# A change to a kernel

A Trainium2 kernel in raw Bass. Each change is traced through the code before it is run; then its result is given, and at the end why.

## The inputs

From the reference program:

~~~python
D_MODEL = 1024
BATCH = 1
SEQ = 256
DEPTH = 2
CONV_DIM = 512
CONV_WIDTH = 31
SB_HEADS = 8
SB_HEAD_DIM = 64
SB_DIM = SB_HEADS * SB_HEAD_DIM
SB_BLOCK = 128
GLA_HEADS = 4
GLA_DK = 128
GLA_DV = 128
GLA_KDIM = GLA_HEADS * GLA_DK
GLA_VDIM = GLA_HEADS * GLA_DV
GLA_GATE_RANK = 16
GLA_GATE_TAU = 16.0
GLA_CHUNK = 64
N_BRANCH = 3
IN_SIZES = (2 * CONV_DIM, 3 * SB_DIM, GLA_KDIM, GLA_KDIM, GLA_VDIM, GLA_VDIM, GLA_GATE_RANK, N_BRANCH * D_MODEL)
IN_COLS = 2 * CONV_DIM + 3 * SB_DIM + 2 * GLA_KDIM + 2 * GLA_VDIM + GLA_GATE_RANK + N_BRANCH * D_MODEL
D_FF = 2816
N_EXPERTS = 8
TOP_K = 2
D_FF_EXPERT = 3584
N_ADA = 6
EPS = 1e-6
kernel_name = 'hybrid_gated_conv_stickbreak_gla_moe'
_drawn_inputs = setup_inputs
def setup_inputs(seed: int = 0) -> dict:
    key = jax.random.key(seed)
    ks = iter(jax.random.split(key, 40))
    def nrm(shape, scale):
        return jax.random.normal(next(ks), shape, jnp.float32) * scale
    def gain(shape):
        return 1.0 + nrm(shape, 0.02)
    L = DEPTH
    ND = (DEPTH + 1) // 2
    NM = DEPTH // 2
    return {
        'x': nrm((BATCH, SEQ, D_MODEL), 1.0),
        'c': nrm((BATCH, D_MODEL), 1.0),
        'ada_w': nrm((L, D_MODEL, N_ADA * D_MODEL), 0.5 * D_MODEL ** -0.5),
        'ada_b': nrm((L, N_ADA * D_MODEL), 0.02),
        'mix_pre_g': gain((L, D_MODEL)),
        'mix_post_g': gain((L, D_MODEL)),
        'ffn_pre_g': gain((L, D_MODEL)),
        'ffn_post_g': gain((L, D_MODEL)),
        'w_in': nrm((L, D_MODEL, IN_COLS), D_MODEL ** -0.5),
        'gla_a2': nrm((L, GLA_GATE_RANK, GLA_KDIM), GLA_GATE_RANK ** -0.5),
        'gla_a_b': nrm((L, GLA_KDIM), 0.02),
        'conv_dw': nrm((L, CONV_WIDTH, CONV_DIM), CONV_WIDTH ** -0.5),
        'conv_dw_b': nrm((L, CONV_DIM), 0.02),
        'conv_ln_g': gain((L, CONV_DIM)),
        'conv_ln_b': nrm((L, CONV_DIM), 0.02),
        'gla_norm_g': gain((L, GLA_VDIM)),
        'w_conv_out': nrm((L, CONV_DIM, D_MODEL), CONV_DIM ** -0.5),
        'w_sb_out': nrm((L, SB_DIM, D_MODEL), SB_DIM ** -0.5),
        'w_gla_out': nrm((L, GLA_VDIM, D_MODEL), GLA_VDIM ** -0.5),
        'w_o': nrm((L, D_MODEL, D_MODEL), D_MODEL ** -0.5),
        'ffn_w_gate': nrm((ND, D_MODEL, D_FF), D_MODEL ** -0.5),
        'ffn_w_up': nrm((ND, D_MODEL, D_FF), D_MODEL ** -0.5),
        'ffn_w_down': nrm((ND, D_FF, D_MODEL), D_FF ** -0.5),
        'router_w': nrm((NM, D_MODEL, N_EXPERTS), D_MODEL ** -0.5),
        'moe_w_gate': nrm((NM, N_EXPERTS, D_MODEL, D_FF_EXPERT), D_MODEL ** -0.5),
        'moe_w_up': nrm((NM, N_EXPERTS, D_MODEL, D_FF_EXPERT), D_MODEL ** -0.5),
        'moe_w_down': nrm((NM, N_EXPERTS, D_FF_EXPERT, D_MODEL), D_FF_EXPERT ** -0.5),
    }
def setup_inputs(seed=0):
    import zlib
    import numpy as np
    out = dict(_drawn_inputs(seed))
    spreads = {}
    factors = {'mix_post_g': 2.83,
     'ffn_post_g': 4.062,
     'gla_a_b': 8.0,
     'conv_dw_b': 4.358,
     'conv_ln_g': 3.386,
     'gla_norm_g': 8.0}
    for name, (base, spread) in spreads.items():
        noise = np.random.default_rng([zlib.crc32(name.encode()), seed]).standard_normal(out[name].shape)
        drawn = base * np.exp(spread * noise) if base else spread * noise
        out[name] = __import__('jax').numpy.asarray(drawn.astype(out[name].dtype))
    for name, factor in factors.items():
        out[name] = (out[name] * factor).astype(out[name].dtype)
    return out
~~~

## The kernel

This version passes the check below. Parts that the changes do not touch are left out, as marked.

~~~python
from contextlib import ExitStack
import concourse.bass as bass
import numpy as np
from concourse import mybir
F32 = mybir.dt.float32
F32R = mybir.dt.float32r
I32 = mybir.dt.int32
U32 = mybir.dt.uint32
ALU = mybir.AluOpType
ACT = mybir.ActivationFunctionType
P = 128
D = 1024
T = 256
DEPTH = 2
KC = D // P
# ... lines 16 to 22 left out
N_EXP = 8
D_FFE = 3584
# ... lines 25 to 30 left out
FT = D_FFE // 512
EU = 6 * FT
# ... lines 33 to 80 left out
VECS = {}
# ... lines 82 to 91 left out
A_GATES = A_H + 2048
# ... lines 93 to 95 left out
A_SK = A_SQ + 1024
A_SV = A_SK + 1024
A_GQ = A_SV + 1024
A_GK = A_GQ + 1024
# ... lines 100 to 103 left out
C_ID, C_ONES, C_LNEG, C_NEG = (A_CONST + P * i for i in range(4))
C_RS = A_CONST + 4 * P
C_RT = C_RS + T
C_MOD = C_RT + T
# ... lines 108 to 112 left out
def program(nc, x_t, vecs, glr_w, a2, router, stream, experts, out_t):
    with ExitStack() as ctx:
        def sb(name, shape, dt=F32):
            return ctx.enter_context(nc.sbuf_tensor(name, shape, dt))
        def sem(name):
            return ctx.enter_context(nc.semaphore(name))
# ... lines 119 to 125 left out
        ints = sb("ints", [P, 24], I32)
        bank = [ctx.enter_context(nc.psum_tensor(f"bank{i}", [P, 512], F32)) for i in range(8)]
        WB = bank[0:3]
        Z = bank[3:5]
        O = bank[5:7]
        M = bank[7]
        def area(at, *dims):
            n = int(np.prod(dims))
            v = ar[:, at:at + n]
            if len(dims) == 2:
                return v.rearrange("p (a b) -> p a b", a=dims[0])
            if len(dims) == 3:
                return v.rearrange("p (a b c) -> p a b c", a=dims[0], b=dims[1])
            return v
        def split_area(at, *dims):
            n = int(np.prod(dims))
            if len(dims) == 1:
                return acts[:, at:at + n]
            return acts[:, at:at + n].rearrange("p (a b) -> p a b", a=dims[0])
        def f32(ap):
            return ap.bitcast(F32)
# ... lines 147 to 149 left out
        ada_acc = {(0, 0): area(A_GATES, 2048), (0, 1): area(A_GATES, 2048),
                   (0, 2): area(A_GATES + 2048, 2048), (1, 0): area(A_GATES + 4096, 2048),
                   (1, 1): area(A_GQ, 2048), (1, 2): area(A_GV, 2048)}
# ... lines 153 to 159 left out
        gq, gk, gv, gg = area(A_GQ, 4, T), area(A_GK, 4, T), area(A_GV, 2, 512), area(A_GG, 4, T)
# ... lines 161 to 165 left out
        ket, s_t = area(A_GK, 1024), area(A_GQ, 1024)
        states = [area(A_SQ, 512), area(A_SQ + 512, 512), area(A_ST + 1024, 512)]
        gla_o, gla_sq, gla_rs = area(A_SK, 4, T), area(A_ST, 4, T), area(A_SQ, 4, T)
        ident, ones = area(C_ID, P), area(C_ONES, P)
# ... lines 170 to 174 left out
        def mod(layer, i):
            at = C_MOD + 80 * layer + 8 * i
            return ar[:, at:at + 8]
        SH_M, SC_M, G_M, SH_F, SC_F, G_F, A_M, P_M, A_F, P_F = range(10)
        def vec(layer, name):
            at, n = VECS[name]
            at += C_VEC + V_LAYER * layer
            return ar[:, at:at + n]
# ... lines 183 to 191 left out
        h_tok = area(A_GATES, 2 * D)
        moe_y = area(A_GATES + 2048, KC * T)
        y_e = area(A_GATES + 4096, D)
        silu_e = [area(A_GATES + 5120 + 512 * i, 512) for i in range(2)]
        act_e = [area(A_SQ + 512 * i, 512) for i in range(2)]
        sel, sel_w, sel_t = area(A_SK, T), area(A_SK + 256, T), area(A_SK + 512, T)
        iota, tril = area(A_SK + 768, P), area(A_SK + 896, P)
        logits, top = area(A_GQ, 16), area(A_GQ + 16, 2, 8)
# ... lines 200 to 206 stand in the diff
        router_sb = area(A_GQ + 256, KC, N_EXP)
        index = sb("index", [P, 2, 8], U32)
        xe_hi, xe_lo = split_area(0, KC * P), split_area(1024, KC * P)
        ae_hi = [split_area(4096 + 1024 * b, 512) for b in range(2)]
        ae_lo = [split_area(4096 + 1024 * b + 512, 512) for b in range(2)]
# ... lines 212 to 217 stand in the diff
        hi_written = sem("hi_written")
        lo_written = sem("lo_written")
        released = sem("raw_slot_released")
        consumed = sem("unit_consumed")
        bank_read = [sem(f"bank_read_{i}") for i in range(WBANKS)]
        x_loaded, vec_loaded, lr_loaded = sem("x_loaded"), sem("vectors_loaded"), sem("low_rank_loaded")
# ... lines 224 to 248 left out
        a_split, c_split, s_split = sem("conv_split"), sem("gla_split"), sem("merged_split")
        y_copied, x_updated = sem("y_copied"), sem("x_updated")
        ff_split, down_copied = sem("ffn_split"), sem("ffn_down_copied")
        stored = sem("output_stored")
        conv_taps, scans = sem("conv_taps"), sem("scans")
        htok_turned, htok_copied = sem("h_turned"), sem("h_tok_copied")
# ... lines 255 to 267 stand in the diff
        for u in W_UNITS:
            BANKS[u] = []
            for _ in range({"out": 2, "down": 0}.get(u[0], 1)):
                BANKS[u].append((uses % WBANKS, uses // WBANKS))
                uses += 1
# ... lines 273 to 280 left out
        def moe_unit(step, k, rounds=0):
            n, w = N_UNITS + k, N_W + k
            landed = step * (16 * EU // RAW) + rounds * 16 + 16 * (n // RAW + 1)
            return n % RAW, landed, k % (SPLIT + 1), step * EU + rounds * RAW + w
        def over_steps(eng, body):
            eng.wait_ge(list_ready, 1)
            n = eng.value_load(ints[0:1, 0:1], min_val=0, max_val=3)
# ... lines 288 to 295 stand in the diff
                sp.wait_ge(released, value)
                sp.dma_start(raw[:, n % RAW, :], src).then_inc(loaded[n % RAW], 16)
            for n in range(RAW):
                sp.dma_start(raw[:, n, :], stream[n]).then_inc(loaded[n], 16)
            rounds = (N_UNITS - RAW) // RAW
            with sp.Fori(0, rounds) as r:
                for s in range(RAW):
                    load(s, r * RAW + s + 1, stream[bass.ds(r * RAW + RAW + s, 1), :, :].rearrange(
# ... lines 304 to 317 stand in the diff
            sp.wait_ge(stored, 16)
        @block.gpsimd
        def _(pool):
            pool.dma_start(ar[:, C_VEC:C_VEC + N_VEC], vecs).then_inc(vec_loaded, 16)
            pool.dma_start(x, x_t).then_inc(x_loaded, 16)
# ... lines 323 to 327 left out
            pool.affine_select(ident, ones, [[-1, P]], ALU.is_equal, 0.0, 0, 1).then_inc(consts, 1)
            for layer in range(DEPTH):
# ... lines 330 to 345 left out
                both = area(A_GQ, 8, P)
# ... lines 347 to 351 left out
            pool.iota(iota, [[1, P]], 0, 0, allow_small_or_imprecise_dtypes=True).then_inc(moe_consts, 1)
            pool.iota(iota8, [[1, 8]], 0, 0, allow_small_or_imprecise_dtypes=True).then_inc(moe_consts, 1)
            pool.affine_select(tril, ones, [[1, P]], ALU.is_gt, 0.0, 0, -1).then_inc(moe_consts, 1)
        @block.scalar
        def _(act):
            steps, norms = [0], [0]
            def link(ins):
                steps[0] += 1
                ins.then_inc(act_step, 1)
                act.wait_ge(act_step, steps[0])
            def write_hi(u):
                slot = POS[u] % RAW
                act.wait_ge(loaded[slot], 16 * (POS[u] // RAW + 1))
                if FREED[u]:
                    act.wait_ge(consumed, FREED[u])
                act.activation(w_hi[SLOT[u]], raw[:, slot, :], ACT.Copy).then_inc(hi_written, 1)
            def rsqrt(to, tmp, sums, n, done):
                link(act.activation(tmp, sums, ACT.Ln, bias=eps, scale=1.0 / n))
                act.activation(to, tmp, ACT.Exp, scale=-0.5).then_inc(done, 1)
            def norm(src):
                norms[0] += 1
                act.activation(squares, src, ACT.Square).then_inc(norm_squares, 1)
                act.wait_ge(norm_sum, norms[0])
                rsqrt(rs, rt, M[:, 0:T], D, norm_rs)
            def copy_unit(u, to, func=ACT.Copy, scale=1.0):
                act.wait_ge(consumed, WPOS[u] + 1)
                b = BANKS[u][0][0]
                act.activation(to, two(bank[b]), func, scale=scale).then_inc(bank_read[b], 1)
            neg_b = area(C_DEC, 16)[:, 0:4]
            def evacuate(layer, i, u):
# ... lines 382 to 385 left out
                elif u[0] == "z" and 4 <= i < 10:
                    part, h = divmod(i - 4, 2)
                    to = sv[:, :, 256 * h:256 * h + 256] if part == 2 else (sq, sk)[part][:, 2 * h:2 * h + 2, :]
                    copy_unit(u, to, scale=SB_DH ** -0.5 if part == 0 else 1.0)
                elif u[0] == "z" and 10 <= i < Z_UNITS:
                    part, h = divmod(i - 10, 2)
                    to = gv[:, :, 256 * h:256 * h + 256] if part == 2 else \
                        (gq, gk, None, gg)[part][:, 2 * h:2 * h + 2, :]
                    copy_unit(u, to, scale=GLA_D ** -0.5 if part == 0 else 1.0)
# ... lines 395 to 405 left out
            def stick_ln(layer, hh):
# ... lines 407 to 413 left out
                link(act.activation(e, Z[hh % 2][:, 0:384], ACT.Abs))
                link(act.activation(e, e, ACT.Exp, scale=-1.0))
                act.activation(e, e, ACT.Ln, bias=1.0).then_inc(ln_ready, 1)
            def stick_att(layer, hh):
                act.wait_ge(arg_ready, layer * SB_HEADS + hh + 1)
                act.activation(flat(stick_e[hh % 2]), Z[hh % 2][:, 0:384], ACT.Exp).then_inc(att_ready, 1)
            def log_a(layer, half):
                act.wait_ge(la_ready, 2 * layer + half + 1)
                if half == 0:
                    act.wait_ge(z_ready, SB_HEADS * (layer + 1))
                for k in range(2):
                    h = 2 * half + k
# ... lines 426 to 429 left out
            def hook(layer, i):
                if i == 1:
                    if layer:
                        act.wait_ge(consumed, WPOS[FFN_UNITS[-1]] + 1)
                        for q in range(4):
                            act.activation(y[:, 2 * q:2 * q + 2, :], two(FB[q]), ACT.Copy).then_inc(down_copied, 1)
# ... lines 436 to 441 left out
                    act.activation(neg_b, vec(layer, "gla_a_b"), ACT.Copy, scale=-1.0).then_inc(lr_copied, 1)
                if i == 2:
                    act.wait_ge(lr_ready, layer + 1)
                    act.activation(glr[0:RANK, :], M[0:RANK, 0:T], ACT.Copy).then_inc(lr_copied, 1)
# ... lines 446 to 462 left out
                if i == 24:
                    act.wait_ge(dec_ready, layer + 1)
                    for t in range(2):
                        act.wait_ge(ke_ready, 2 * layer + t + 1)
                        act.activation(ket[:, 512 * t:512 * t + 512], Z[t][:, :], ACT.Copy).then_inc(ke_copied, 1)
                    for t in range(2):
                        act.wait_ge(sc_ready, 2 * layer + t + 1)
                        act.activation(s_t[:, 512 * t:512 * t + 512], O[t][:, :], ACT.Copy).then_inc(sc_copied, 1)
                if i == 26:
                    for t in range(2):
                        act.wait_ge(go_ready, 2 * layer + t + 1)
                        act.activation(gla_o[:, 2 * t:2 * t + 2, :], two(O[t]), ACT.Copy).then_inc(go_copied, 1)
                        act.activation(gla_sq[:, 2 * t:2 * t + 2, :], two(O[t]), ACT.Square).then_inc(go_copied, 1)
                if i == 27:
                    act.wait_ge(gs_ready, 2 * (layer + 1))
                    link(act.activation(gla_sq[:, 0:2, :], two(M), ACT.Ln, bias=eps, scale=1.0 / GLA_D))
                    link(act.activation(gla_sq[:, 2:4, :], two(Z[0]), ACT.Ln, bias=eps, scale=1.0 / GLA_D))
                    act.activation(gla_rs, gla_sq, ACT.Exp, scale=-0.5).then_inc(gr_ready, 1)
                    act.wait_ge(mean_ready, layer + 1)
                    act.activation(rt, Z[1][:, 0:T], ACT.Copy, scale=1.0 / CONV).then_inc(mean_copied, 1)
# ... lines 483 to 485 left out
                if i == 29:
                    act.wait_ge(var_ready, layer + 1)
                    rsqrt(rs, rt, Z[1][:, 0:T], CONV, cv_rs)
# ... lines 489 to 536 left out
            for q in range(4):
                act.wait_ge(htok_turned, q + 1)
                act.activation(h_tok[:, 512 * q:512 * q + 512], (O[0], O[1], M, Z[1])[q][:, :],
                               ACT.Copy).then_inc(htok_copied, 1)
            def moe_hi(step, k, rounds=0):
                slot, landed, s, w = moe_unit(step, k, rounds)
                act.wait_ge(loaded[slot], landed)
                act.wait_ge(consumed, w - SPLIT)
                act.activation(w_hi[s], raw[:, slot, :], ACT.Copy).then_inc(hi_written, 1)
# ... lines 546 to 557 stand in the diff
                            moe_hi(step, 4 + 6 * r + j, q * 2)
                        silu_tile(step, 4 + 6 * r + 1, 1 - r, q * 2)
                        for j in range(4, 6):
# ... lines 561 to 575 stand in the diff
        @block.vector
        def _(dve):
            steps, norms = [0], [0]
            def link(ins):
                steps[0] += 1
                ins.then_inc(dve_step, 1)
                dve.wait_ge(dve_step, steps[0])
            def write_lo(u):
                w = WPOS[u]
                dve.wait_ge(hi_written, w + 1)
                dve.tensor_tensor(w_lo[SLOT[u]], raw[:, POS[u] % RAW, :], f32(w_hi[SLOT[u]]),
                                  ALU.subtract).then_inc(lo_written, 1)
                dve.wait_ge(lo_written, w + 1)
                dve.sem_inc(released, 1)
            def add_ada(u):
# ... lines 591 to 595 left out
                if k == 0:
                    if (layer, g) == (0, 1):
                        dve.wait_ge(ada_reduced, 1)
                    ins = dve.tensor_scalar(acc, w, cond[:, 0:1], None, ALU.mult)
                else:
                    ins = dve.scalar_tensor_tensor(acc, w, cond[:, k:k + 1], acc, ALU.mult, ALU.add)
                ins.then_inc(released, 1)
                dve.wait_ge(released, n + 1)
                if k == KC - 1:
                    dve.sem_inc(ada_summed, 1)
            def finish_mods(layer, g):
                dve.wait_ge(ada_reduced, 3 * layer + g + 1)
                at = C_MOD + 80 * layer + 16 * g
                link(dve.tensor_tensor(ar[:, at:at + 16], M[:, 16 * g:16 * g + 16],
                                       vec(layer, "ada_b")[:, 16 * g:16 * g + 16], ALU.add))
                if g == 0:
                    ins = dve.scalar_tensor_tensor(mod(layer, A_M), mod(layer, SC_M), 1.0,
                                                   vec(layer, "mix_pre_g"), ALU.add, ALU.mult)
                elif g == 1:
                    ins = dve.tensor_tensor(mod(layer, P_M), mod(layer, G_M), vec(layer, "mix_post_g"), ALU.mult)
                else:
                    link(dve.tensor_tensor(mod(layer, P_F), mod(layer, G_F), vec(layer, "ffn_post_g"), ALU.mult))
                    ins = dve.scalar_tensor_tensor(mod(layer, A_F), mod(layer, SC_F), 1.0,
                                                   vec(layer, "ffn_pre_g"), ALU.add, ALU.mult)
                ins.then_inc(mods_ready, 1)
                dve.wait_ge(mods_ready, 3 * layer + g + 1)
            def split(hi, lo, src, done, value):
                link(dve.tensor_copy(hi, src))
                dve.tensor_tensor(lo, src, f32(hi), ALU.subtract).then_inc(done, 1)
                dve.wait_ge(done, value)
            def norm_in(layer, a, b, split_too=True):
                norms[0] += 1
                dve.wait_ge(norm_rs, norms[0])
                link(dve.tensor_tensor(hf, x, bcast(rs, KC), ALU.mult))
                for c in range(KC):
                    ins = dve.tensor_scalar(hf[:, c, :], hf[:, c, :], mod(layer, a)[:, c:c + 1],
                                            mod(layer, b)[:, c:c + 1], ALU.mult, ALU.add)
# ... lines 633 to 637 left out
            def norm_out(src, layer, p, value):
                norms[0] += 1
                dve.wait_ge(norm_rs, norms[0])
                link(dve.tensor_tensor(src, src, bcast(rs, KC), ALU.mult))
                for c in range(KC):
                    ins = dve.scalar_tensor_tensor(x[:, c, :], src[:, c, :], mod(layer, p)[:, c:c + 1],
                                                   x[:, c, :], ALU.mult, ALU.add)
# ... lines 645 to 648 left out
            def glu(layer, h):
                u = ("z", layer, 2 * h + 1, 0)
                wait_read(dve, ("z", layer, 2 * h, 0))
                dve.wait_ge(consumed, WPOS[u] + 1)
                dve.wait_ge(pad_zeroed, layer + 1)
                b, before = BANKS[u][0]
                dve.tensor_tensor(ypad[:, 2 * h:2 * h + 2, TAPS - 1:YW], two(bank[b]), sig,
                                  ALU.mult).then_inc(bank_read[b], 1)
                dve.wait_ge(bank_read[b], before + 1)
            taps_done = {}
            def taps(layer, pair, k0, k1):
                for k in range(k0, min(k1, TAPS)):
                    for c in (2 * pair, 2 * pair + 1):
                        w = vec(layer, "conv_dw")[:, TAPS * c + k:TAPS * c + k + 1]
                        src, acc = ypad[:, c, k:k + T], conv_acc[:, c, :]
                        if k == 0:
                            ins = dve.tensor_scalar(acc, src, w, vec(layer, "conv_dw_b")[:, c:c + 1],
                                                    ALU.mult, ALU.add)
                        else:
                            dve.wait_ge(conv_taps, taps_done[c])
                            ins = dve.scalar_tensor_tensor(acc, src, w, acc, ALU.mult, ALU.add)
# ... lines 670 to 673 left out
            def stick_sp(layer, hh):
# ... lines 675 to 678 left out
                dve.scalar_tensor_tensor(flat(stick_s[hh % 2]), Z[hh % 2][:, 0:384], 0.0,
                                         flat(stick_e[hh % 2]), ALU.max, ALU.add).then_inc(sp_ready, 1)
# ... lines 681 to 683 left out
            def gla_cum(layer):
                dve.wait_ge(soft_ready, layer + 1)
                link(dve.tensor_tensor(cum, cum, gap, ALU.add))
                for h in range(GLA_HEADS):
                    for c in range(4):
                        s = cum[:, h, CH * c:CH * c + CH]
                        ins = dve.tensor_tensor_scan(gap[:, h, CH * c:CH * c + CH], ones[:, 0:CH], s, 0.0,
                                                     ALU.mult, ALU.add)
# ... lines 692 to 695 left out
                dve.tensor_tensor(area(A_SK, 16, CH), c4[:, :, CH - 1:CH].to_broadcast([P, 16, CH]), c4,
                                  ALU.subtract).then_inc(cum_ready, 1)
            def gla_decay(layer):
                dve.wait_ge(exp_ready, 3 * (layer + 1))
                link(dve.tensor_copy(area(C_DEC, 16), area(A_SV, 16, CH)[:, :, CH - 1]))
                link(dve.tensor_tensor(e_in, gq, e_in, ALU.mult))
                link(dve.tensor_tensor(gap, gk, gap, ALU.mult))
                dve.tensor_tensor(e_out, gk, e_out, ALU.mult).then_inc(dec_ready, 1)
            def gla_states(layer):
                for j in range(3):
                    src = (M, Z[0], Z[1])[j]
                    dve.wait_ge(ds_ready, 3 * layer + j + 1)
                    if j == 0:
                        ins = dve.tensor_copy(states[0], src[:, :])
                        link(ins)
                    else:
                        for h in range(GLA_HEADS):
                            c = P * h
                            ins = dve.scalar_tensor_tensor(states[j][:, c:c + P], states[j - 1][:, c:c + P],
                                                           decay[:, h, j:j + 1], src[:, c:c + P],
                                                           ALU.mult, ALU.add)
                            link(ins)
                dve.sem_inc(st_ready, 1)
            def gla_scale(layer):
                dve.wait_ge(gr_ready, layer + 1)
                for h in range(GLA_HEADS):
                    link(dve.scalar_tensor_tensor(gla_o[:, h, :], gla_o[:, h, :],
                                                  vec(layer, "gla_norm_g")[:, h:h + 1], gla_rs[:, h, :],
                                                  ALU.mult, ALU.mult))
            def merge(layer, i, u):
                _, _, b, half = u
                dve.wait_ge(consumed, WPOS[u] + 1)
                if half == 0:
# ... lines 729 to 731 left out
                for j in range(2):
                    q = 2 * half + j
                    bk, before = BANKS[u][j]
                    g = gates[:, 8 * b + 2 * q:8 * b + 2 * q + 2, :]
                    to = merged[:, 2 * q:2 * q + 2, :] if b == 1 else g
                    dve.tensor_tensor(to, two(bank[bk]), g, ALU.mult).then_inc(bank_read[bk], 1)
                    dve.wait_ge(bank_read[bk], before + 1)
                    if b != 1:
                        link(dve.tensor_tensor(merged[:, 2 * q:2 * q + 2, :], merged[:, 2 * q:2 * q + 2, :],
                                               g, ALU.add))
            def hook(layer, i):
# ... lines 743 to 764 left out
                if i == 26:
                    dve.wait_ge(conv_taps, tap_count[0])
                    dve.sem_inc(conv_done, 1)
# ... lines 768 to 773 left out
                if i == 27:
                    gla_scale(layer)
                    dve.wait_ge(mean_copied, layer + 1)
                    dve.tensor_tensor(conv_acc, conv_acc, bcast(rt, 4), ALU.subtract).then_inc(centred, 1)
                if i == 29:
                    dve.wait_ge(centred, layer + 1)
                    dve.wait_ge(cv_rs, layer + 1)
                    dve.tensor_tensor(conv_acc, conv_acc, bcast(rs, 4), ALU.mult).then_inc(cv_scaled, 1)
# ... lines 782 to 784 left out
                if i == 31:
                    dve.wait_ge(gg_silu, layer + 1)
                    link(dve.tensor_tensor(gla_o, gla_o, gg, ALU.mult))
# ... lines 788 to 801 left out
            for layer in range(DEPTH):
# ... lines 803 to 808 left out
                if layer == 0:
                    for i, u in enumerate(FFN_UNITS):
# ... lines 811 to 813 left out
                        if i >= LAG and FFN_UNITS[i - LAG][0] == "up":
# ... lines 815 to 817 left out
                            dve.wait_ge(consumed, WPOS[b] + 1)
                            bk, before = BANKS[b][0]
                            dve.tensor_tensor(prod[t % 2], two(bank[bk]), silu_g[t % 2],
                                              ALU.mult).then_inc(bank_read[bk], 1)
# ... lines 822 to 830 left out
            link(dve.tensor_copy(logits, Z[0][:, 0:16]))
            for t in range(2):
# ... lines 833 to 836 left out
                link(dve.tensor_tensor(prob[:, t, 0:1], top[:, t, 1:2], top[:, t, 0:1], ALU.subtract))
            dve.sem_inc(gap_ready, 1)
            dve.wait_ge(exp_done, 1)
            link(dve.tensor_scalar(prob[:, :, 0], prob[:, :, 1], 1.0, None, ALU.add))
            link(dve.reciprocal(prob[:, :, 0], prob[:, :, 0]))
            link(dve.tensor_tensor(prob[:, :, 1], prob[:, :, 1], prob[:, :, 0], ALU.mult))
            for t in range(2):
                link(dve.tensor_scalar(pick[:, t, :], iota8, index_f[:, t, 0:1], None, ALU.is_equal))
                link(dve.tensor_scalar(pick2[:, t, :], iota8, index_f[:, t, 1:2], None, ALU.is_equal))
                link(dve.tensor_scalar(comb[:, t, :], pick[:, t, :], prob[:, t, 0:1], None, ALU.mult))
                link(dve.scalar_tensor_tensor(comb[:, t, :], pick2[:, t, :], prob[:, t, 1:2],
                                              comb[:, t, :], ALU.mult, ALU.add))
# ... lines 849 to 856 stand in the diff
            for j in range(3):
                link(dve.scalar_tensor_tensor(hits, place8, float(j + 1), over, ALU.is_equal, ALU.mult))
# ... lines 859 to 866 stand in the diff
                dve.tensor_tensor(w_lo[s], raw[:, slot, :], f32(w_hi[s]),
                                  ALU.subtract).then_inc(lo_written, 1)
                dve.wait_ge(lo_written, w + 1)
                dve.sem_inc(released, 1)
            def multiply(step, k, odd, t, rounds=0):
                dve.wait_ge(silu_done, step * FT + t + 1)
                dve.wait_ge(consumed, moe_unit(step, k, rounds)[3] + 1)
                dve.tensor_tensor(act_e[odd], bank[2 * odd + 1][:, :], silu_e[odd],
                                  ALU.mult).then_inc(act_done, 1)
            def split_tile(step, odd, t):
                dve.wait_ge(turned, step * FT + t + 1)
# ... lines 878 to 923 stand in the diff
            norms = [0]
            pe.wait_ge(consts, 5)
            def parts(w, slot):
                return ((w_hi[slot], True), (w_hi[slot], False), (w_lo[slot], True))
            def reduce_mods(layer, g):
# ... lines 929 to 946 left out
            def project(u, hi, lo):
                s = begin(u)
                out = two(bank[BANKS[u][0][0]])
# ... lines 950 to 955 left out
                mm.then_inc(consumed, 1)
            def project_tokens(u, hi, lo):
                s = begin(u)
                out = two(bank[BANKS[u][0][0]])
# ... lines 960 to 965 left out
                mm.then_inc(consumed, 1)
            def project_branch(u, hi, lo):
                s = begin(u)
                for c in range(4):
                    out = two(bank[BANKS[u][c // 2][0]])
# ... lines 971 to 975 left out
                mm.then_inc(consumed, 1)
            def project_down(u):
# ... lines 978 to 989 left out
                mm.then_inc(consumed, 1)
            def stick_z(layer, hh):
# ... lines 992 to 995 left out
                pe.matmul(Z[hh % 2][:, 0:T], k[:, 0:P], q, start=True, stop=False, skip_group_check=True)
                pe.matmul(Z[hh % 2][:, T:T + P], k[:, P:T], q[:, P:T], start=False, stop=False,
                          skip_group_check=True).then_inc(z_ready, 1)
            def stick_sum(layer, hh):
                z, s = Z[hh % 2], flat(stick_s[hh % 2])
# ... lines 1001 to 1023 left out
            def log_a(layer, half):
                if half:
# ... lines 1026 to 1029 left out
                for k in range(2):
                    h = 2 * half + k
# ... lines 1032 to 1034 left out
            def gla_turn(layer):
                pe.wait_ge(dec_ready, layer + 1)
                pe.wait_ge(o_split, 4 * (layer + 1))
                for t in range(2):
                    for h in range(GLA_HEADS):
                        mm = pe.transpose(Z[t][:, P * h:P * h + P], gap[:, h, P * t:P * t + P], ident)
# ... lines 1041 to 1046 left out
            def gla_states(layer):
                pe.wait_ge(ke_copied, 2 * (layer + 1))
                pe.wait_ge(la_read, 8 * (layer + 1))
                for j in range(3):
                    p, t = CH * (j % 2), j // 2
                    for h in range(GLA_HEADS):
                        mm = pe.matmul((M, Z[0], Z[1])[j][:, P * h:P * h + P],
# ... lines 1054 to 1071 left out
            def gla_sums(layer):
                pe.wait_ge(go_copied, 4 * (layer + 1))
                for t in range(2):
                    pe.matmul((M, Z[0])[t][:, :], ones, area(A_ST + 512 * t, 512), start=True,
                              stop=True).then_inc(gs_ready, 1)
            def conv_sums(layer, src, ready, value, done):
                pe.wait_ge(ready, value)
                for c in range(4):
                    mm = pe.matmul(Z[1][:, 0:T], ones, src[:, c, :], start=(c == 0), stop=(c == 3))
# ... lines 1081 to 1156 left out
            for t in range(2):
                for k in range(KC):
                    mm = pe.matmul(Z[0][:, 8 * t:8 * t + 8], hf[:, k, P * t:P * t + P], router_sb[:, k, :],
                                   start=(k == 0), stop=(k == KC - 1))
            mm.then_inc(logits_done, 1)
            for q in range(4):
                t, half = divmod(q, 2)
                for c in range(4):
                    mm = pe.transpose((O[0], O[1], M, Z[1])[q][:, P * c:P * c + P],
                                      hf[:, 4 * half + c, P * t:P * t + P], ident)
                mm.then_inc(htok_turned, 1)
            pe.wait_ge(routed, 1)
            pe.matmul(Z[0][:, 16:24], tril, pick_f[:, 0:8], start=True, stop=True)
            pe.matmul(Z[0][:, 24:32], ones, pick_f[:, 0:8], start=True, stop=False)
            pe.matmul(Z[0][:, 24:32], tril, pick_f[:, 8:16], start=False, stop=True)
# ... lines 1172 to 1177 stand in the diff
                return s
            def gate_up(step, k, b, half, rounds=0):
                s = moe_begin(step, k, rounds)
                for kk in range(4):
                    c = P * (4 * half + kk)
                    for n, (w, high) in enumerate(parts(None, s)):
                        mm = pe.matmul(bank[b][:, :], (xe_hi if high else xe_lo)[:, c:c + P],
                                       w[:, 512 * kk:512 * kk + 512],
                                       start=(half == 0 and kk == 0 and n == 0),
                                       stop=(half == 1 and kk == 3 and n == 2))
                mm.then_inc(consumed, 1)
            def down(step, k, odd, half, t, first=False, last=False, rounds=0):
                if half == 0:
                    pe.wait_ge(ae_split, step * FT + t + 1)
                s = moe_begin(step, k, rounds)
                for f in range(2):
                    c = P * (2 * half + f)
                    for d in range(2):
                        for n, (w, high) in enumerate(parts(None, s)):
                            mm = pe.matmul(bank[5 + d][:, :], (ae_hi if high else ae_lo)[odd][:, c:c + P],
                                           w[:, 1024 * f + 512 * d:1024 * f + 512 * d + 512],
                                           start=(first and half == 0 and f == 0 and n == 0),
                                           stop=(last and half == 1 and f == 1 and n == 2),
                                           skip_group_check=True)
                mm.then_inc(consumed, 1)
            def turn(step, odd, t):
                pe.wait_ge(act_done, step * FT + t + 1)
# ... lines 1205 to 1246 stand in the diff
                    gate_up(step, k + j, 2 * odd, j, rounds)
                for j in range(2):
                    gate_up(step, k + 2 + j, 2 * odd + 1, j, rounds)
# ... lines 1250 to 1258 stand in the diff
                mm = pe.matmul(M[:, 0:T], ones, area(A_SQ, KC, T)[:, c, :], start=(c == 0), stop=(c == KC - 1))
            mm.then_inc(norm_sum, 1)
def lay_out(inputs):
    f = {k: np.asarray(v) for k, v in inputs.items()}
    def channels(v):
        return v.reshape(-1, P).T
# ... lines 1265 to 1294 left out
    experts = np.empty((N_EXP, EU, P, WORDS), np.float32)
    for e in range(N_EXP):
# ... lines 1297 to 1303 left out
        for t in range(FT):
# ... lines 1305 to 1307 left out
        units += downs(FT - 1)
# ... lines 1309 to 1311 left out
    return {
# ... lines 1313 to 1316 left out
        "router": f["router_w"][0].reshape(KC, P, N_EXP).transpose(1, 0, 2),
        "stream": stream,
        "experts": experts.reshape(N_EXP * EU, P, WORDS),
    }
def kernel(**inputs):
# ... lines 1322 to 1332 left out
    return np.ascontiguousarray(result.transpose(1, 0, 2).reshape(D, T).T)[None]
~~~

## The check

Each version is built for the chip and then run in the instruction-level simulator with its race detector on. The run must end, and the outputs must be finite and agree with the reference within bounds. A version can fail by a data race, a semaphore race, a deadlock, NaN or inf, wrong values, a read of memory that it has not written, or a refusal by the build. The simulator fills memory that was never written with NaN and refuses most reads of bytes that still belong to an earlier tile. The race detector takes semaphore waits and drains, with what follows from them, as order. Queue order serves between TensorE's matmuls and transposes, except in the row-tile case below; on another engine it does not order a compute instruction's write after an earlier compute instruction's read, whatever the distance. It also counts as data races, when nothing orders them, two engines on one PSUM bank and 32-partition quadrant, reads included; two matmuls from different row tiles of one tiling mode into one bank and quadrant; and two Pool instructions in which different Q7 cores both read or both write the same 16 partitions, the cores being counted from each operand's start partition. A wait on an engine's compute instruction covers its earlier compute instructions. Most reads of SBUF or PSUM bytes last written under another tensor's name are refused, padding included.

## Change 1, to the kernel above

~~~diff
--- before.py
+++ after.py
@@ -200,7 +200,9 @@
         index_f, iota8 = area(A_GQ + 32, 2, 8), area(A_GQ + 48, 8)
         pick, pick_f = area(A_GQ + 56, 2, 8), area(A_GQ + 56, 16)
         comb, comb_f = area(A_GQ + 72, 2, 8), area(A_GQ + 72, 16)
-        rank, rank2 = area(A_GQ + 88, 16), area(A_GQ + 104, 16)
+        places, chosen, weights = (area(A_GQ + 512 + 32 * i, 2, 16) for i in range(3))
+        places_f, chosen_f, weights_f = (area(A_GQ + 512 + 32 * i, 32) for i in range(3))
+        column_f = area(A_GQ + 608, 12)
         prob, pick2 = area(A_GQ + 120, 2, 2), area(A_GQ + 124, 2, 8)
         over, place8 = area(A_GQ + 140, 8), area(A_GQ + 148, 8)
         list_f, hits = area(A_GQ + 156, 8), area(A_GQ + 164, 8)
@@ -212,6 +214,7 @@
         merged = area(A_H, KC, T)
         def flat(buffer):
             return buffer.rearrange("p a b -> p (a b)")[:, 0:384]
+        SCATTER = (bank[2], bank[3], bank[7], bank[4])
         FB = Z + O
         ADA_TURN = (3, 6, 9)
         loaded = [sem(f"unit_loaded_{i}") for i in range(RAW)]
@@ -255,13 +258,12 @@
         logits_done, gap_ready, exp_done = sem("logits_done"), sem("logit_gap_ready"), sem("router_exp_done")
         routed, counted, list_ready = sem("routed"), sem("tokens_counted"), sem("overflow_list_ready")
         moe_consts = sem("moe_constants_written")
-        sel_ready, sel_turned, selt_copied = (sem("selection_ready"), sem("selection_turned"),
-                                              sem("selection_t_copied"))
+        sel_ready, sel_turned = sem("selection_ready"), sem("selection_turned")
         gathered, xe_hi_done, xe_split = sem("gathered"), sem("expert_input_high"), sem("expert_input_split")
         silu_done, act_done, turned = sem("silu_done"), sem("act_done"), sem("act_turned")
         ae_hi_done, ae_split = sem("act_high"), sem("act_split")
         ye_copied, scattered, moe_added = sem("expert_y_copied"), sem("scattered"), sem("moe_added")
-        moe_finished = sem("moe_finished")
+        sel_zeroed, sel_w_ready = sem("selection_zeroed"), sem("weighted_selection_ready")
         block = ctx.enter_context(nc.Block())
         BANKS = {}
         uses = 0
@@ -288,8 +290,9 @@
             with eng.If(n > 0):
                 with eng.Fori(0, n) as j:
                     expert = eng.value_load(ints[0:1, bass.ds(j + 1, 1)], min_val=0, max_val=N_EXP - 1)
-                    body(j + N_EXP, expert, True)
+                    body(j + N_EXP, expert)
                 eng.nop()
+            return n + N_EXP
         @block.sync
         def _(sp):
             def load(n, value, src):
@@ -304,14 +307,14 @@
                         "a p n -> p (a n)"))
             for n in range(RAW + rounds * RAW, N_UNITS):
                 load(n, n - RAW + 1, stream[n])
-            def expert_step(step, expert, over):
+            def expert_step(step, expert):
                 with sp.Fori(0, EU // RAW) as q:
                     for s in range(RAW):
                         load(N_UNITS + s, step * EU + q * RAW + (N_UNITS + s - RAW + 1),
                              experts[bass.ds(expert * EU + q * RAW + s, 1), :, :].rearrange(
                                  "a p n -> p (a n)"))
             with sp.Fori(0, N_EXP) as g:
-                expert_step(g, g, False)
+                expert_step(g, g)
             over_steps(sp, expert_step)
             sp.wait_ge(x_updated, 2 * DEPTH)
             sp.dma_start(out_t, x).then_inc(stored, 16)
@@ -546,12 +549,13 @@
             def silu_tile(step, k, odd, rounds=0):
                 act.wait_ge(consumed, moe_unit(step, k, rounds)[3] + 1)
                 act.activation(silu_e[odd], bank[2 * odd][:, :], ACT.Silu).then_inc(silu_done, 1)
-            def expert_step(step, expert, over):
-                for k in range(4):
-                    moe_hi(step, k)
+            def expert_step(step, expert):
+                moe_hi(step, 0)
+                moe_hi(step, 1)
+                expert_result(step)
+                moe_hi(step, 2)
+                moe_hi(step, 3)
                 silu_tile(step, 1, 0)
-                act.wait_ge(sel_turned, step + 1)
-                act.activation(sel_t, bank[7][:, 0:T], ACT.Copy).then_inc(selt_copied, 1)
                 with act.Fori(0, (FT - 1) // 2) as q:
                     for r in range(2):
                         for j in range(4):
@@ -561,15 +565,18 @@
                             moe_hi(step, 4 + 6 * r + j, q * 2)
                 for k in (EU - 2, EU - 1):
                     moe_hi(step, k)
-                act.wait_ge(consumed, moe_unit(step, EU - 1)[3] + 1)
+            def expert_result(step):
+                act.wait_ge(sel_turned, step + 1)
+                act.activation(sel_t, bank[7][:, 0:T], ACT.Copy).then_inc(ye_copied, 1)
                 for half in range(2):
                     act.activation(y_e[:, 512 * half:512 * half + 512], bank[5 + half][:, :],
                                    ACT.Copy).then_inc(ye_copied, 1)
             with act.Fori(0, N_EXP) as g:
-                expert_step(g, g, False)
-            over_steps(act, expert_step)
+                expert_step(g, g)
+            n_steps = over_steps(act, expert_step)
+            expert_result(n_steps)
             norms[0] += 1
-            act.wait_ge(moe_finished, 1)
+            act.wait_ge(moe_added, n_steps * 4 + 4)
             act.activation(area(A_SQ, 2048), moe_y, ACT.Square).then_inc(norm_squares, 1)
             act.wait_ge(norm_sum, norms[0])
             rsqrt(rs, rt, M[:, 0:T], D, norm_rs)
@@ -849,8 +856,13 @@
                 link(dve.tensor_tensor(pick[:, t, :], pick[:, t, :], pick2[:, t, :], ALU.add))
             dve.sem_inc(routed, 1)
             dve.wait_ge(counted, 1)
-            link(dve.tensor_copy(rank, Z[0][:, 16:32]))
-            link(dve.tensor_scalar(rank2, rank, float(P), None, ALU.subtract))
+            for t in range(2):
+                r = Z[0][:, 16 + 8 * t:24 + 8 * t]
+                link(dve.tensor_copy(places[:, t, 0:8], r))
+                link(dve.tensor_scalar(places[:, t, 8:16], r, float(P), None, ALU.subtract))
+                for i in range(2):
+                    link(dve.tensor_copy(chosen[:, t, 8 * i:8 * i + 8], pick[:, t, :]))
+                    link(dve.tensor_copy(weights[:, t, 8 * i:8 * i + 8], comb[:, t, :]))
             link(dve.tensor_scalar(over, Z[0][:, 32:40], float(P), None, ALU.is_gt))
             link(dve.tensor_tensor_scan(place8, ones[:, 0:8], over, 0.0, ALU.mult, ALU.add))
             link(dve.tensor_copy(list_f[:, 0:1], place8[:, 7:8]))
@@ -859,8 +871,13 @@
                 link(dve.tensor_tensor(hits, hits, iota8, ALU.mult))
                 link(dve.reduce_sum(list_f[:, j + 1:j + 2], hits, mybir.AxisListType.X))
             link(dve.tensor_copy(ints[:, 0:4], list_f[:, 0:4]))
+            link(dve.tensor_copy(column_f[:, 0:8], iota8))
+            link(dve.memset(column_f[:, 8:12], 0.0))
+            link(dve.tensor_scalar(column_f[:, 8:11], list_f[:, 1:4], float(N_EXP), None, ALU.add))
+            link(dve.tensor_copy(ints[:, 8:20], column_f))
             dve.sem_inc(list_ready, 1)
             link(dve.memset(moe_y, 0.0))
+            dve.memset(sel_w, 0.0).then_inc(sel_zeroed, 1)
             def moe_lo(step, k, rounds=0):
                 slot, _, s, w = moe_unit(step, k, rounds)
                 dve.wait_ge(hi_written, w + 1)
@@ -878,46 +895,51 @@
                 dve.tensor_copy(ae_hi[odd], bank[4][:, :]).then_inc(ae_hi_done, 1)
                 dve.wait_ge(ae_hi_done, step * FT + t + 1)
                 dve.tensor_tensor(ae_lo[odd], bank[4][:, :], f32(ae_hi[odd]), ALU.subtract).then_inc(ae_split, 1)
-            def select(expert, over):
-                ranks = rank2 if over else rank
+            def select(step, to, w, ready):
+                column = dve.value_load(ints[0:1, bass.ds(step + 8, 1)], min_val=0, max_val=15)
                 for t in range(2):
-                    col = bass.ds(expert + 8 * t, 1)
-                    for to, w in ((sel, pick_f), (sel_w, comb_f)):
-                        dve.tensor_scalar(to[:, P * t:P * t + P], iota, ranks[:, col], w[:, col],
-                                          ALU.is_equal, ALU.mult).then_inc(sel_ready, 1)
-            def expert_step(step, expert, over):
-                select(expert, over)
-                for half in range(2):
-                    dve.wait_ge(gathered, step * 2 + half + 1)
-                    src = (bank[7], bank[4])[half]
-                    c = 512 * half
-                    dve.tensor_copy(xe_hi[:, c:c + 512], src[:, :]).then_inc(xe_hi_done, 1)
-                    dve.wait_ge(xe_hi_done, step * 2 + half + 1)
-                    dve.tensor_tensor(xe_lo[:, c:c + 512], src[:, :], f32(xe_hi[:, c:c + 512]),
-                                      ALU.subtract).then_inc(xe_split, 1)
+                    col = bass.ds(column + 16 * t, 1)
+                    dve.tensor_scalar(to[:, P * t:P * t + P], iota, places_f[:, col], w[:, col],
+                                      ALU.is_equal, ALU.mult).then_inc(ready, 1)
+            def split_input(step, half):
+                dve.wait_ge(gathered, step * 2 + half + 1)
+                src = (bank[7], bank[4])[half]
+                c = 512 * half
+                dve.tensor_copy(xe_hi[:, c:c + 512], src[:, :]).then_inc(xe_hi_done, 1)
+                dve.wait_ge(xe_hi_done, step * 2 + half + 1)
+                dve.tensor_tensor(xe_lo[:, c:c + 512], src[:, :], f32(xe_hi[:, c:c + 512]),
+                                  ALU.subtract).then_inc(xe_split, 1)
+            def add_result(step):
+                for p in range(4):
+                    dve.wait_ge(scattered, step * 4 + p + 1)
+                    to = moe_y[:, 512 * p:512 * p + 512]
+                    dve.tensor_tensor(to, to, SCATTER[p][:, :], ALU.add).then_inc(moe_added, 1)
+            def expert_step(step, expert):
                 for k in range(4):
                     moe_lo(step, k)
+                add_result(step)
+                dve.wait_ge(sel_turned, step + 1)
+                select(step, sel_w, weights_f, sel_w_ready)
                 multiply(step, 3, 0, 0)
-                split_tile(step, 0, 0)
                 with dve.Fori(0, (FT - 1) // 2) as q:
                     for r in range(2):
                         t = q * 2 + (1 + r)
-                        for j in range(5):
+                        moe_lo(step, 4 + 6 * r, q * 2)
+                        split_tile(step, r, t - 1)
+                        for j in range(1, 6):
                             moe_lo(step, 4 + 6 * r + j, q * 2)
                         multiply(step, 4 + 6 * r + 3, 1 - r, t, q * 2)
-                        moe_lo(step, 4 + 6 * r + 5, q * 2)
-                        split_tile(step, 1 - r, t)
-                for k in (EU - 2, EU - 1):
-                    moe_lo(step, k)
-                for p in range(4):
-                    dve.wait_ge(scattered, step * 4 + p + 1)
-                    to = moe_y[:, 512 * p:512 * p + 512]
-                    dve.tensor_tensor(to, to, (bank[7], bank[4])[p % 2][:, :], ALU.add).then_inc(moe_added, 1)
+                select(step + 1, sel, chosen_f, sel_ready)
+                split_tile(step, 0, FT - 1)
+                for half in range(2):
+                    moe_lo(step, EU - 2 + half)
+                    split_input(step + 1, half)
+            select(0, sel, chosen_f, sel_ready)
+            for half in range(2):
+                split_input(0, half)
             with dve.Fori(0, N_EXP) as g:
-                expert_step(g, g, False)
-            over_steps(dve, expert_step)
-            link(dve.tensor_copy(list_f[:, 0:1], iota8[:, 0:1]))
-            dve.sem_inc(moe_finished, 1)
+                expert_step(g, g)
+            add_result(over_steps(dve, expert_step))
             norm_out(area(A_GATES + 2048, KC, T), 1, P_F, 2 * DEPTH)
         @block.tensor
         def _(pe):
@@ -1172,6 +1194,7 @@
             pe.matmul(Z[0][:, 32:40], ones, pick_f[:, 0:8], start=True, stop=False)
             pe.matmul(Z[0][:, 32:40], ones, pick_f[:, 8:16], start=False, stop=True).then_inc(counted, 1)
             pe.wait_ge(htok_copied, 4)
+            pe.wait_ge(sel_zeroed, 1)
             def moe_begin(step, k, rounds=0):
                 _, _, s, w = moe_unit(step, k, rounds)
                 pe.wait_ge(lo_written, w + 1)
@@ -1205,42 +1228,51 @@
                 for c in range(4):
                     mm = pe.transpose(bank[4][:, P * c:P * c + P], act_e[odd][:, P * c:P * c + P], ident)
                 mm.then_inc(turned, 1)
-            def expert_step(step, expert, over):
-                pe.wait_ge(sel_ready, step * 4 + 4)
-                for half in range(2):
-                    for c in range(4):
-                        for t in range(2):
-                            at = D * t + P * (4 * half + c)
-                            mm = pe.matmul((bank[7], bank[4])[half][:, P * c:P * c + P],
-                                           h_tok[:, at:at + P], sel[:, P * t:P * t + P],
-                                           start=(t == 0), stop=(t == 1))
-                    mm.then_inc(gathered, 1)
+            def gather(step, half):
+                if half == 0:
+                    pe.wait_ge(sel_ready, step * 2 + 2)
+                for c in range(4):
+                    for t in range(2):
+                        at = D * t + P * (4 * half + c)
+                        mm = pe.matmul((bank[7], bank[4])[half][:, P * c:P * c + P],
+                                       h_tok[:, at:at + P], sel[:, P * t:P * t + P],
+                                       start=(t == 0), stop=(t == 1))
+                mm.then_inc(gathered, 1)
+            def turn_selection():
+                for t in range(2):
+                    mm = pe.transpose(bank[7][:, P * t:P * t + P], sel_w[:, P * t:P * t + P], ident)
+                mm.then_inc(sel_turned, 1)
+            def scatter(step):
+                pe.wait_ge(ye_copied, step * 3 + 3)
+                pe.wait_ge(xe_split, step * 2 + 2)
+                for p in range(4):
+                    for c in range(2):
+                        d = P * (2 * p + c)
+                        mm = pe.matmul(SCATTER[p][:, T * c:T * c + T], y_e[:, d:d + P], sel_t,
+                                       start=True, stop=True)
+                    mm.then_inc(scattered, 1)
+            def expert_step(step, expert):
                 pe.wait_ge(xe_split, step * 2 + 2)
                 for k in range(2):
                     gate_up(step, k, 0, k)
+                scatter(step)
                 for k in range(2):
                     gate_up(step, 2 + k, 1, k)
-                for t in range(2):
-                    mm = pe.transpose(bank[7][:, P * t:P * t + P], sel_w[:, P * t:P * t + P], ident)
-                mm.then_inc(sel_turned, 1)
+                pe.wait_ge(moe_added, step * 4 + 4)
                 turn(step, 0, 0)
                 for r in range(2):
                     tile(step, r, 0, r + 1, r == 0)
                 with pe.Fori(1, (FT - 1) // 2) as q:
                     for r in range(2):
                         tile(step, r, q * 2, q * 2 + (1 + r), False)
+                gather(step + 1, 0)
+                pe.wait_ge(ae_split, step * FT + FT)
+                gather(step + 1, 1)
                 for half in range(2):
                     down(step, EU - 2 + half, 0, half, FT - 1, last=True)
-                pe.wait_ge(ye_copied, step * 2 + 2)
-                pe.wait_ge(selt_copied, step + 1)
-                for p in range(4):
-                    if p >= 2:
-                        pe.wait_ge(moe_added, step * 4 + p - 1)
-                    for c in range(2):
-                        d = P * (2 * p + c)
-                        mm = pe.matmul((bank[7], bank[4])[p % 2][:, T * c:T * c + T], y_e[:, d:d + P], sel_t,
-                                       start=True, stop=True)
-                    mm.then_inc(scattered, 1)
+                pe.wait_ge(xe_split, step * 2 + 3)
+                pe.wait_ge(sel_w_ready, step * 2 + 2)
+                turn_selection()
             def tile(step, r, rounds, t, first):
                 k, odd = 4 + 6 * r, 1 - r
                 for j in range(2):
@@ -1250,9 +1282,13 @@
                 down(step, k + 4, 1 - odd, 0, t - 1, first=first, rounds=rounds)
                 turn(step, odd, t)
                 down(step, k + 5, 1 - odd, 1, t - 1, rounds=rounds)
+            gather(0, 0)
+            gather(0, 1)
+            pe.wait_ge(xe_split, 1)
+            turn_selection()
             with pe.Fori(0, N_EXP) as g:
-                expert_step(g, g, False)
-            over_steps(pe, expert_step)
+                expert_step(g, g)
+            scatter(over_steps(pe, expert_step))
             norms[0] += 1
             pe.wait_ge(norm_squares, norms[0])
             for c in range(KC):
~~~

### Trace

1. The diff, in order.
 - Names: `rank`/`rank2` become `places`, `chosen`, `weights` (32 words each from `A_GQ + 512`) and `column_f` (12 words at `A_GQ + 608`). `SCATTER` = banks 2, 3, 7, 4.
 - Semaphores: `selt_copied` and `moe_finished` go; `sel_zeroed` and `sel_w_ready` come.
 - `over_steps` returns `n + N_EXP`; SP only loses an argument.
 - ScalarE: `expert_result(step)` moves into the next step, after `moe_hi` 1.
 - VectorE: tables, `ints[:, 8:20]`, the `sel_w` memset, and `select`, `split_input`, `add_result` in a new order.
 - TensorE: `gather`, `turn_selection` and `scatter`, skewed by one step.

2. Space and indices. The tables cover `A_GQ` 512 to 608 and `column_f` 608 to 620. `router_sb` covers 256 to 320 and the small routing tiles shown end near 172, so none of these overlaps the tables. `column_f` holds 0..7, three list entries plus 8, then 0. `ints[:, 8:20]` has 12 entries and `ints` has 24 columns. `select(step + 1)` reaches step 11 when n = 3, which is `ints[19]` and was written. Column 15 + 16 = 31 stays within 32. With n = 0, `select(8)` reads an entry of 0 + 8 = 8: a valid column whose gather is never used by an expert. Every table write is linked before `value_load`. Closed.

3. Do the tables carry the same values? Columns 0..7 hold ranks and 8..15 ranks minus 128, per half t; `chosen` and `weights` duplicate `pick` and `comb` over both ranges. An overflow entry e + 8 selects the shifted rank with the right weight. The values match the old `rank2` path.

4. Step 0 adds a result that no expert made. Is it finite and zero? Banks 5 and 6 hold the `htok_turned` transposes in all 512 columns, so `y_e` is finite. `sel_w` is memset to 0, TensorE waits for `sel_zeroed`, and the first `turn_selection` puts zeros in bank 7. `sel_t` is 0, hence `scatter(0)` writes 0. No unwritten bytes are read.

5. Counts.
 - `sel_turned`: 1 before the loop, s+2 after step s. `expert_result(s)` waits s+1, and so does the `sel_w` overwrite.
 - `ye_copied`: 3 per result; `scatter(s)` waits 3s+3.
 - `gathered`, `xe_split` and `sel_ready`: 2 before the loop, 2 per step after; waits for step 0 are 2, 2 and 2.
 - `moe_added`: 4 per add. With n = 0, the last `add_result(8)` gives 36, and ScalarE waits 8*4+4 = 36. With n = 3, 48 against 48.
Each of these semaphores is raised by one engine only, so no foreign increment can satisfy a wait.

6. Banks 2, 3, 7, 4 at `scatter(s)`. Banks 2 and 3 were last read in tile t = 5, and `turn` waited on its `act_done`; that multiply follows `silu_done`. At s = 0 the router reads of bank 3 precede VectorE's `xe_split` 2, and earlier ScalarE reads precede `ye_copied` 3. Bank 7 was read by `split_input` half 0 and by the `sel_t` copy; both waits stand in `scatter`. Bank 4 is covered by `xe_split` 2s+2. While VectorE adds these four, TensorE works on bank 1. `pe.wait_ge(moe_added, step * 4 + 4)` then precedes `turn` into bank 4 and tile 1's writes to banks 2 and 3. This closes the collision question, which the Trainium skill's PSUM page frames per bank and quadrant.

7. Banks 7 and 4 at the end of step s. `gather(step + 1, 0)` writes bank 7 after `moe_added`. `gather(step + 1, 1)` writes bank 4 after `ae_split` s*7+7, whose instruction is the last reader in `split_tile(step, 0, FT - 1)`. `turn_selection` overwrites bank 7 only after `xe_split` 2s+3. Banks 5 and 6: the next `first` down follows `scatter`, which waited for the copies to `y_e`. The removed `consumed` wait in `expert_result` is replaced by `sel_turned`, raised later on TensorE than the final down.

8. SBUF reuse.
 - `sel` is rewritten after VectorE waited on both `gathered` counts of the old one.
 - `sel_w` is rewritten after `sel_turned`.
 - `xe_hi` for s+1 is written after `gathered`, which TensorE raises after the last gate/up of step s.
 - `y_e` and `sel_t` are rewritten after `sel_turned` s+1, behind `scatter(s-1)`.
 - `moe_y` is read again by VectorE one step later. The race detector does not take queue order for such a read, but `moe_added` → TensorE → `scattered` → VectorE does order it.

9. The split moved past the next tile's first `moe_lo`. Do the buffers agree? At r = 0, t = 1 the call is `split_tile(step, 0, 0)`; at r = 1, t = 2 it is (1, 1); the last is (0, 6). These match `turn`'s parity. `ae_hi[1]` for t = 3 waits `turned` of tile 3, behind tile 2's second down, which read t = 1. `act_e[0]` for t = 2 is written after `turned` of t = 0.

10. Can the order deadlock? In tile t VectorE does `moe_lo` k, split t-1, `moe_lo` k+1..k+5, multiply t. TensorE does four gate/ups, down k+4 (needs split t-1, already done), turn t (needs the multiply), down k+5. `moe_hi` k+5 waits for `consumed` of an earlier unit; for any ring of at least one slot that is at most unit k+4, which depends on no multiply of tile t. Tail: `select`, split 6, `moe_lo(EU - 2)`, half 0, `moe_lo(EU - 1)`, half 1, against `gather` 0, `ae_split`, `gather` 1, downs; each wait looks backwards.

11. Start of the next step. ScalarE does `moe_hi` 0 and 1, then waits `sel_turned`, whose TensorE inputs (`sel_w_ready` 2s+2, `xe_split` 2s+3) were already issued. With a two-slot ring, `moe_hi` 2 needs unit 0 consumed, and gate_up 0 precedes `scatter`. VectorE's `moe_lo` 2 and 3 need `moe_hi` 2 and 3; with a one-slot ring, `moe_hi` 3 needs gate_up 2, which needs `ye_copied`, already given. `add_result` then finds `scattered`. No cycle.

12. Exit. The final `scatter(n_steps)` finds `expert_result(n_steps)` and `split_input(n_steps, …)`. The square writes `A_SQ` for 2048 words, over `act_e`, `sel`, `sel_w`, `sel_t`, `iota` and `tril`; its `moe_added` wait covers VectorE's earlier reads and, through `scattered`, TensorE's. Bank 7's norm sum follows `norm_squares`. Operands are fp32 and legal: VectorE takes one PSUM input per add.

13. Forecast. No fault emerges. The riskiest new access is `scatter` into banks 2, 3, 7 and 4 amid the gate/up work, closed by its `ye_copied` and `xe_split` waits and the later `moe_added` wait. Residual doubt lies in the register value returned by `over_steps` and in unprinted ring constants. A pass is expected.

Verdict before the run: it passes the check (chance of passing: 85 in 100).

### Result

The version passed the check.

## Why change 1 passed

A near version failed with a data race:

~~~text
PsumBankConflict: PSUM bank conflict (core 0): PE WRITE(bank4) and the earlier DVE READ(bank4) both use PSUM bank 4, partitions 0-31, and nothing orders them: the earlier instruction is DVE instruction #1350 and engine PE is only synchronized with DVE instructions through #1348.
Prior Instruction I-3752 : DVE TensorTensor wait:S[expert_input_high]>=R[DVE_tmp_3747] out=[dt.float32r@acts_set+1536:[[10240, 128], [1, 512]]] in=[dt.float32@bank4_set:[[512, 128], [1, 512]], dt.float32@acts_set+512:[[10240, 128], [1, 512]]] op=AluOpType.subtract  update:S[expert_input_split]++1
[cut]
~~~

From that version to this one:

~~~diff
--- before.py
+++ after.py
@@ -1245,4 +1245,5 @@
             def scatter(step):
                 pe.wait_ge(ye_copied, step * 3 + 3)
+                pe.wait_ge(xe_split, step * 2 + 2)
                 for p in range(4):
                     for c in range(2):
~~~

The delicate place is the exit call `scatter(over_steps(pe, expert_step))`. `SCATTER[3]` is `bank[4]`. On the last step VectorE still runs `split_input(step + 1, 1)`, which reads `bank[4]` for a gather that no expert uses. The only `xe_split` wait TensorE meets between that gather and the exit call is `pe.wait_ge(xe_split, step * 2 + 3)`, which covers half 0 alone. `ye_copied` comes from ScalarE, behind `sel_turned`, and says nothing of half 1.

The line that holds is `pe.wait_ge(xe_split, step * 2 + 2)` inside `scatter`. With n = 0 the exit call waits for 18 while the last loop wait was 7*2+3 = 17. Inside `expert_step` the same count is already waited for before `gate_up`, so there the line repeats an order.

The near version lacks only that line. Its message names a VectorE subtract that reads `bank4` and `acts_set+512`, writes `acts_set+1536` and raises `expert_input_split`: this is half 1 of `split_input`. TensorE was synchronized only through #1348, the read is #1350. The part of the message shown does not print the TensorE instruction. It is the exit scatter: the one added line stands in `scatter`, and every scatter in a step is covered without it.

The rule is in the message and the check: two engines on one PSUM bank and quadrant need an order, reads included.

On a chip. No chip run of this version is shown, and a pass in the simulator leaves that open.

The trace in hindsight. The forecast was right. Step 6 decided it: "Bank 4 is covered by `xe_split` 2s+2" names the wait whose absence fails in the near version. Step 6 did not separate the calls, and step 12 only said that the exit scatter "finds" `split_input(n_steps, …)`; the exit is the one call where the line is not a repeat. The recount agrees: 36 and 48 for `moe_added`, `ints[19]` for step 11, `ae_split` s*7+7. The pass settles, for the simulator and the inputs it ran, the doubt of step 13 about the value returned by `over_steps` and the ring constants. Steps 10 and 11 left the ring size open and argued for any size; step 2's overlap check covers printed areas only.

To carry over. When a loop is skewed so that each step prepares the next, check the call after the loop on its own: a wait at the head of the step does not reach it, and the last, unused preparation may still be reading a PSUM bank that the call writes.
